# A change to a kernel

A Trainium2 kernel in Tile. Each change is traced through the code before it is run; then its result is given, and at the end why.

## The inputs

From the reference program:

~~~python
D_MODEL = 1024
BATCH = 1
SEQ = 1024
DEPTH = 1
CHUNK = 64
N_META = 16
Q_BLOCK = 128
N_PAD = Q_BLOCK - N_META
PREFIX = N_PAD + N_META
MIX_WIDTH = D_MODEL
RET_HEADS = 4
RET_DV = (MIX_WIDTH // 2) // RET_HEADS
RET_DK = RET_DV // 2
FOX_HEADS = 8
FOX_DH = (MIX_WIDTH // 2) // FOX_HEADS
D_FF = 2816
CONV_W = 3
ROPE_BASE = 10000.0
EPS = 1e-6
NEG = -1e30
RET_QK = RET_HEADS * RET_DK
RET_V = RET_HEADS * RET_DV
FOX_W = FOX_HEADS * FOX_DH
SPLIT_POINTS = (RET_QK, 2 * RET_QK, 2 * RET_QK + RET_V, 2 * RET_QK + 2 * RET_V,
                2 * RET_QK + 2 * RET_V + FOX_W, 2 * RET_QK + 2 * RET_V + 2 * FOX_W,
                2 * RET_QK + 2 * RET_V + 3 * FOX_W)
IN_WIDTH = 2 * RET_QK + 2 * RET_V + 3 * FOX_W + FOX_HEADS
kernel_name = "hymba_retention_fox_convffn_block"
_drawn_inputs = setup_inputs
def setup_inputs(seed: int = 0) -> dict:
    key = jax.random.key(seed)
    ks = jax.random.split(key, 13)
    f32 = jnp.float32
    return {
        "x": jax.random.normal(ks[0], (BATCH, SEQ, D_MODEL), f32),
        "meta_tokens": jax.random.normal(ks[1], (N_META, D_MODEL), f32),
        "attn_norm_g": 1.0 + 0.02 * jax.random.normal(ks[2], (DEPTH, D_MODEL), f32),
        "w_in": jax.random.normal(ks[3], (DEPTH, D_MODEL, IN_WIDTH), f32) * D_MODEL ** -0.5,
        "fox_forget_b": jax.random.uniform(ks[4], (DEPTH, FOX_HEADS), f32, 1.0, 5.0),
        "ret_norm_g": 1.0 + 0.02 * jax.random.normal(ks[5], (DEPTH, RET_V), f32),
        "w_out": jax.random.normal(ks[6], (DEPTH, MIX_WIDTH, D_MODEL), f32) * MIX_WIDTH ** -0.5,
        "ffn_norm_g": 1.0 + 0.02 * jax.random.normal(ks[7], (DEPTH, D_MODEL), f32),
        "w_up": jax.random.normal(ks[8], (DEPTH, D_MODEL, 2 * D_FF), f32) * D_MODEL ** -0.5,
        "conv_w": jax.random.normal(ks[9], (DEPTH, CONV_W, D_FF), f32) * CONV_W ** -0.5,
        "conv_b": 0.02 * jax.random.normal(ks[10], (DEPTH, D_FF), f32),
        "w_down": jax.random.normal(ks[11], (DEPTH, D_FF, D_MODEL), f32) * D_FF ** -0.5,
        "final_norm_g": 1.0 + 0.02 * jax.random.normal(ks[12], (D_MODEL,), f32),
    }
def setup_inputs(seed=0):
    import zlib
    import numpy as np
    out = dict(_drawn_inputs(seed))
    spreads = {}
    factors = {'attn_norm_g': 2.919,
     'ret_norm_g': 6.514,
     'ffn_norm_g': 4.136,
     'conv_b': 6.086,
     'final_norm_g': 2.891}
    for name, (base, spread) in spreads.items():
        noise = np.random.default_rng([zlib.crc32(name.encode()), seed]).standard_normal(out[name].shape)
        drawn = base * np.exp(spread * noise) if base else spread * noise
        out[name] = __import__('jax').numpy.asarray(drawn.astype(out[name].dtype))
    for name, factor in factors.items():
        out[name] = (out[name] * factor).astype(out[name].dtype)
    return out
~~~

## The kernel

This version passes the check below. Parts that the changes do not touch are left out, as marked.

~~~python
from contextlib import ExitStack, nullcontext
import numpy as np
import concourse.bass as bass
import concourse.tile as tile
from concourse import mybir
from concourse.bass import bass_isa
from concourse._compat import with_exitstack
F32 = mybir.dt.float32
F32R = mybir.dt.float32r
AF = mybir.ActivationFunctionType
ALU = mybir.AluOpType
PSUM = bass.MemoryType.PSUM
DRAM = bass.MemoryType.DRAM
P = 128
NM = 16
NF = 1024
NT = NM + NF
Q0 = 14
NQ = NT - Q0
KT = 8
NH_R = 4
NH_F = 8
NFT = 22
EPS = 1e-6
NEG = -1e30
CH_Q = [(0, 342), (342, 342), (684, 342)]
CX_T = [(0, 272), (272, 256), (528, 256), (784, 256)]
CX_Q = [(0, 258), (258, 256), (514, 256), (770, 256)]
TT = [(0, NM)] + [(NM + P * j, P) for j in range(8)]
QTILES = [(Q0, NM - Q0)] + [(NM + P * j, P) for j in range(8)]
KTILES = [(P * j, min(P, NT - P * j)) for j in range(9)]
S_AG, S_FG, S_LG, S_RG = 0, 8, 16, 24
S_CW, S_CB, S_FB, S_END = 28, 94, 116, 124
FX = {}
# ... lines 35 to 42 left out
RVW = [520, 512]
CHUNKS = [(14, 242), (256, 256), (512, 256), (768, 272)]
CW = 272
XG = [0, NM + 256, NM+512, NM+768, NT]
XT = [0, 3, 5, 7, 9]
RVE = "dve"
GL = [0, 0, 1, 1]
W1 = [1, 1, 1, 1, 1, 1, 1, 1]
XB = 4
RV = 3
LW = [[max(0, q + n - max(q, P * j)) for j in range(9) if P * j < q + n] for q, n in CHUNKS]
GRP = 2
RA, SR = 3, (6, 7, 9, 10)
NATIVE = (2, 3)
NA = 6
NB_ = 0
RB = 2
AHEAD = 1
ND = CHUNKS[3][0] - Q0
GP = 3
WARM = 9
WAB = 2
W0P = 3
NM_ = 2
SCALE = [[], [], [0, 1], [4, 5]]
SC6 = 1
SCP = 0
FIN = 1
FCH = [(0, 512), (512, 256), (768, 256)]
SU, SPR = 3, 6
FO = ((15, 0, 0), (16, 0, 1), (18, 0, 2), (20, 0, 3), (22, 0, 4))
FP = ((16, 0, 6), (19, 0, 7))
FD = ((0, 5), (1, 0), (1, 1))
@with_exitstack
def tile_hymba_block(ctx, tc, xt, xn, wrv0, wrv1, wft, wout, wup, wdn, small, cst, rope, dtab, out):
    nc = tc.nc
    act, dve, pool, pe, sp = nc.scalar, nc.vector, nc.gpsimd, nc.tensor, nc.sync
    def f(t):
        return t.bitcast(F32)
    def mk(es, name, bufs=1, **kw):
        return es.enter_context(tc.tile_pool(name=name, bufs=bufs, reuse_waits="tile", **kw))
    cp = mk(ctx, "const")
    dr = ctx.enter_context(tc.tile_pool(name="dram", bufs=1, space=DRAM))
# ... lines 86 to 90 left out
    mix_d = [dr.tile([P, NQ], F32, name=f"mix{k}") for k in range(KT)]
    def bank(pl):
        n = names[id(pl)]
        return pl.tile([P, 512], F32, tag=n, name=n)
    sm = cp.tile([P, S_END], F32, name="sm")
    idf = cp.tile([P, P], F32, name="idf")
    idr = cp.tile([P, P], F32R, name="idr")
    ones = cp.tile([P, 1], F32, name="ones")
    epsc = cp.tile([P, 1], F32, name="epsc")
    msk = cp.tile([P, P], F32R, name="msk")
    c_d = dr.tile([3, 9 * NH_F * P], F32, name="c_d")
    rts = [cp.tile([P, 9], F32, name=f"rts{i}") for i in range(len(XG) - 1)]
    r9 = cp.tile([P, 9], F32, name="r9")
    rT = cp.tile([9, P], F32, name="rT")
    def split(hi, lo, src, eng_lo):
        act.copy(hi, src)
        eng_lo.tensor_tensor(lo, src, f(hi), op=ALU.subtract)
# ... lines 108 to 110 left out
    def xbuf(ci, name):
        return xp.tile([P, KT * 272 if ci == 0 else 2 * NQ], F32R, tag="x0" if ci == 0 else "xc", name=name,
                       bufs=2 if ci == 0 else 6)
    xc = [[xbuf(ci, f"x{e}{ci}")[:, :KT * (b - a)].rearrange("p (k n) -> p k n", k=KT) for e in "hl"]
          for ci, (a, b) in enumerate(zip(XG, XG[1:]))]
    def X(e, k, a, n):
        ci = max(i for i in range(4) if XG[i] <= a)
        return xc[ci][e][:, k, a - XG[ci]:a - XG[ci] + n]
    wb = ExitStack()
    wf = mk(wb, "wf", 2)
    rb = wf.tile([P, NT], F32, name="rb", bufs=1)
    wge = ExitStack()
    wg = mk(wge, "wg", 2)
    def stage(nm, dt=F32):
        return sp_.tile([P, NT], dt, tag="st", name=nm)
    def load_ft(name, eng_lo, after=None):
        off = FX[name]
        hs, ls = [], []
        for half in range(2):
            raw = wf.tile([P, 512], F32, tag="raw", name="f_raw", bufs=RB)
            with tc.issue_after(after.ins) if after is not None else nullcontext():
                sp.dma_start(raw, wft[:, off + half * 512:off + (half + 1) * 512])
            h = wg.tile([P, 4, P], F32R, tag="fh", name="f_hi")
            l = wg.tile([P, 4, P], F32R, tag="fl", name="f_lo")
# ... lines 135 to 138 left out
    def proj_t(unit, chunks, t0):
        hs, ls = unit
        pss = []
        for a, n in chunks:
            pss.append(bank(pj)[:, :n])
            for k in range(KT):
                w_h, w_l = hs[k // 4][:, k % 4, :], ls[k // 4][:, k % 4, :]
                for i, (w_, e) in enumerate(((w_h, 0), (w_h, 1), (w_l, 0))):
                    pe.matmul(pss[-1], lhsT=w_, rhs=X(e, k, t0 + a, n),
                              start=(k == 0 and i == 0), stop=(k == KT - 1 and i == 2))
            yield pss[-1], (a, n)
    def proj_n(wt, k, ps, t0, c0, w):
        w_h, w_l = wt[k]
        x_h, x_l = X(0, k, t0, P), X(1, k, t0, P)
        pe.matmul(ps[:, :w], lhsT=x_h, rhs=w_h[:, c0:c0 + w], start=(k == 0), stop=False)
        pe.matmul(ps[:, :w], lhsT=x_h, rhs=w_l[:, c0:c0 + w], start=False, stop=False)
        pe.matmul(ps[:, :w], lhsT=x_l, rhs=w_h[:, c0:c0 + w], start=False, stop=(k == KT - 1))
    def load_rv(p, wr, pool_, k):
        w = RVW[p]
        raw = pool_.tile([P, 520], F32, tag="raw", name="rv_raw", bufs=RV)
        sp.dma_start(raw[:, :w], (wrv0, wrv1)[p][:, k * w:(k + 1) * w])
        h = wr.tile([P, 520], F32R, tag="rh", name="rv_hi", bufs=8)
        l = wr.tile([P, 520], F32R, tag="rl", name="rv_lo", bufs=8)
        split(h[:, :w], l[:, :w], raw[:, :w], (dve if RVE == "dve" or (RVE == "mix" and k % 2) else pool) if p == 0 else (dve, pool)[W1[k]])
        return h, l
    def forget_gates(bb, z):
        n = 9 * NH_F
        zf = z.rearrange("p a b -> p (a b)")
        t1, t2, t3, t4 = [bb.tile([P, n], F32, tag=f"fg{i}", name=f"fg{i}") for i in range(4)]
# ... lines 168 to 180 left out
        tri = bb.tile([P, 2 * P], F32, tag="tri", name="tri")
# ... lines 182 to 185 left out
        cs = bb.tile([P, n], F32, tag="fg3", name="cs")
        cp_ = bb.tile([P, n], F32, tag="fg1", name="cp")
        dve.tensor_scalar(cs, ps[:, :n], -1.0, None, op0=ALU.mult)
        dve.tensor_copy(cp_, ps[:, n:2 * n])
        for j in range(1, 8):
            c = slice(NH_F * j, NH_F * (j + 1))
            dve.tensor_tensor(cp_[:, c], cp_[:, c], cp_[:, NH_F * (j - 1):NH_F * j], op=ALU.add)
        dve.tensor_tensor(cs[:, NH_F:], cs[:, NH_F:], cp_[:, :n - NH_F], op=ALU.subtract)
        pst = bank(pq)
        ct = bb.tile([P, 2 * P], F32, tag="tri", name="ct")
        for i in range(3):
            c_ = bb.tile([P, n], F32R, tag="fg0", name="cpc")
# ... lines 198 to 204 left out
    sq_d = [dr.tile([P, NQ], F32, name=f"sq{s}") for s in range(2)]
    def head_sum(h, rs_, sq, c_):
        pool.partition_all_reduce(rs_, sq, P, bass_isa.ReduceOp.add)
        sp.dma_start(ro_d[h][:, c_], rs_[0:1, :])
    def retention(p, wt, ps_first):
        rw = RVW[p] - 256
        ots = [gp.tile([P, NQ], F32, tag="g", name="ot") for _ in range(2)]
        dts = []
        for s in range(2):
            dt = bk.tile([P, 514], F32, tag="dt", name="dt", bufs=2)
            sp.dma_start(dt, dtab[2 * p + s])
            dts.append(dt)
        rss = [bb.tile([P, P], F32, tag="rs", name="rs", bufs=2) for _ in range(2)]
        r2s = [None, None]
        if p == 0:
            z = bk.tile([P, 9, NH_F], F32, tag="z", name="z")
            pool.memset(z, 200.0)
        ev = [0]
        for b in range(4):
# ... lines 224 to 230 left out
            for j in js:
                t0, r = TT[j]
                tb = bk.tile([P, 384], F32, tag="ropet", name="ropet", bufs=3)
# ... lines 234 to 240 left out
                y = bk.tile([P, 4, 2, 32], F32, tag="ry", name="ry", bufs=2)
# ... lines 242 to 247 left out
                t1 = bk.tile([P, 4, 2, 32], F32, tag="rt1", name="rt1", bufs=2)
                t2 = bk.tile([P, 4, 2, 32], F32, tag="rt2", name="rt2", bufs=2)
# ... lines 250 to 254 left out
                nq = bk.tile([P, 384], F32R, tag="nq", name="nq", bufs=4)
                nk = bk.tile([P, 4, 64], F32R, tag="nk", name="nk", bufs=5)
# ... lines 257 to 264 left out
            for nm in ("ka", "qa", "ql", "kb", "qb"):
                if nm != "ql":
                    ops[nm] = bk.tile([P, CW], F32R, tag=nm, name=nm, bufs=2)
                def src(j, r):
                    nkf = nks[j].rearrange("p a b -> p (a b)")
                    return {"ka": nkf[:r, 0:P], "kb": nkf[:r, P:256], "qa": nqs[j][:r, 0:P],
                            "qb": nqs[j][:r, P:256], "ql": nqs[j][:r, 256:384]}[nm]
# ... lines 272 to 283 left out
            for j in js:
# ... lines 285 to 291 left out
                vn = bk.tile([P, 2, 2, P], F32R, tag="vn", name="vn", bufs=5)
# ... lines 293 to 298 left out
            for s in range(2):
# ... lines 300 to 304 left out
                for (j, q_) in keys:
# ... lines 306 to 311 left out
                    sf = bb.tile([P, 258], F32, tag="sf", name="sf", bufs=2)
                    sh = bb.tile([P, 258], F32R, tag="sh", name="sh", bufs=3)
                    sl = bb.tile([P, 258], F32R, tag="sl", name="sl", bufs=3)
# ... lines 315 to 335 left out
                if b < 3:
# ... lines 337 to 342 left out
                    R = rss[s]
                    tmp = bb.tile([P, P], F32, tag="rtmp", name="rtmp", bufs=1)
# ... lines 345 to 352 left out
                    r2 = bb.tile([P, P], F32R, tag=f"r2{s}", name="r2", bufs=2)
# ... lines 354 to 358 left out
        def fin():
            for s in range(2):
                h = 2 * p + s
                sq = bb.tile([P, NQ], F32, tag="rsq", name="rsq") if p == 0 else stage("rsq")[:, :NQ]
                act.activation(sq, ots[s], AF.Square)
                if p == 1:
                    sqs.append(sq)
                    sp.dma_start(mix_d[h], ots[s])
                else:
                    sp.dma_start(sq_d[s], sq)
            if p == 0:
                forget_gates(bb, z)
# ... lines 371 to 376 left out
    qz = [[bk.tile([P, CW], F32R, name=f"qz{i}{s}") for s in range(2)] for i in range(2)]
# ... lines 378 to 380 left out
    warm = cp.tile([P, 1], F32, name="warm")
# ... lines 382 to 384 left out
    XW = max(b - a for a, b in zip(XG, XG[1:]))
    lx = []
    wt0 = []
    zt = xsp.tile([P, 640], F32R, name="zt")
# ... lines 389 to 398 left out
    def load_x(k, gi):
        c0, c1 = XG[gi], XG[gi + 1]
        n = c1 - c0
        xs = xsp.tile([P, XW], F32, tag="xs", name="xs", bufs=XB)[:, :n]
        lx.append(sp.dma_start(xs, xt[:, k * NT + c0:k * NT + c1]))
        if gi == 0:
            wt0.append(load_rv(0, wr, xsp, k))
        g = sm[:, S_AG + k:S_AG + k + 1]
        act.activation(xc[gi][0][:, k, :], xs, AF.Copy, scale=g)
        dve.scalar_tensor_tensor(xc[gi][1][:, k, :], xs, g, f(xc[gi][0])[:, k, :], op0=ALU.mult, op1=ALU.subtract)
    def rt_cols(gi):
        tiles = TT[XT[gi]:XT[gi + 1]]
        n = len(tiles)
        r_ = rts[gi][:, XT[gi]:XT[gi] + n]
        for i, (t0, r) in enumerate(tiles):
            xr = xsp.tile([P, 1024], F32, tag="xr", name="xr", bufs=2)
            lx.append(sp.dma_start(xr[:r], xn[t0:t0 + r, :]))
            act.activation(xr[:r], xr[:r], AF.Square, accum_out=r_[:r, i:i + 1])
        act.activation(r_, r_, AF.Sqrt, bias=epsc, scale=1.0 / 1024)
        dve.reciprocal(r_, r_)
# ... lines 419 to 437 left out
    ro_d = [dr.tile([1, NQ], F32, name=f"ro{h}") for h in range(4)]
    def norms():
        for i, r in enumerate(rts):
            dve.tensor_copy(r9[:, XT[i]:XT[i + 1]], r[:, XT[i]:XT[i + 1]])
        rb_d = dr.tile([1, NT], F32, name="rb_d")
        ps = bank(pv)
        pe.transpose(ps[:9, :P], r9, idf)
        act.copy(rT, ps[:9, :P])
        sp.dma_start(rb_d[:, 0:NM], rT[0:1, 0:NM])
        sp.dma_start(rb_d[:, NM:].rearrange("o (j p) -> (o j) p", p=P), rT[1:9, :])
        sp.dma_start(rb, rb_d.to_broadcast([P, NT]))
# ... lines 449 to 451 left out
    mixg_d = [dr.tile([P, NQ], F32, name=f"mixg{h}") for h in range(7)]
    def gate(h, gt, o, late=False):
        for ps, (a, n) in proj_t(load_ft(f"rg{h}", (dve, pool)[GL[h]], lx[-1] if h == 0 else None), CX_Q, Q0):
            dve.tensor_tensor(gt[:, a:a + n], ps, rb[:, Q0 + a:Q0 + a + n], op=ALU.mult)
        act.activation(gt, gt, AF.Silu)
        if late:
            sp.dma_start(o, ro_d[h].to_broadcast([P, NQ]))
            dve.tensor_tensor(gt, gt, o, op=ALU.mult)
            sp.dma_start(o, mix_d[h])
        dve.scalar_tensor_tensor(gt, gt, sm[:, S_RG + h:S_RG + h + 1], o, op0=ALU.mult, op1=ALU.mult)
        sp.dma_start(mixg_d[h] if late else mix_d[h], gt)
    EARLY = 6
    units_w = ["fq0", "fk0", "fv0", "fq1", "fk1", "fv1", "rg2", "fq2", "fk2", "fv2", "rg3", "fq3", "fk3", "fv3"] + [f"wo{d}" for d in range(KT)]
    raws, wts, qst, kst = {}, {}, {}, {}
    def w_dma(u):
        if u < len(units_w):
            nm = units_w[u]
            src = wout[int(nm[2])] if nm[:2] == "wo" else wft[:, FX[nm]:FX[nm] + KT * P]
            raws[u] = []
            for hf in range(2):
                n = (NA - 4) * P if nm[:2] == "wo" and int(nm[2]) < EARLY and hf else 512
                raw = wf.tile([P, 512], F32, tag="raw", name="f_raw", bufs=RB)
                sp.dma_start(raw[:, :n], src[:, hf * 512:hf * 512 + n])
                raws[u].append((raw, n // P))
# ... lines 476 to 491 left out
    fp = mk(fa, "fp", 1, side="right")
# ... lines 493 to 495 left out
    HS = (slice(0, 64), slice(64, P))
    m7 = []
    k1, kB, q1, qB, qm = [[fp.tile([P, NT], F32R, name=f"{n}{s}") for s in range(2)]
# ... lines 499 to 506 left out
    va = [(fq, fp)[i].tile([P, 9, 4, 64], F32R, name=f"va{i}") for i in range(2)]
    acc = fp.tile([P, NQ], F32, name="acc")
    onr = fp.tile([P, P], F32R, name="onr")
    pool.memset(f(onr), 1.0)
    mxs = [fp.tile([P, 9, 3], F32, name=f"mx{i}") for i in range(2)]
    for t in mxs:
        pool.memset(t, NEG)
    rs_d = [dr.tile([1, NQ], F32, name=f"rs{i}") for i in range(2)]
    md = [dr.tile([2, 9 * P], F32, name=f"md{i}") for i in range(2)]
    def w_split(u):
        if u < len(units_w):
            wts[u] = []
            for raw, n in raws.pop(u):
                h = wg.tile([P, 4, P], F32R, tag="fh", name="f_hi")
                l = wg.tile([P, 4, P], F32R, tag="fl", name="f_lo")
                split(h[:, :n], l[:, :n], raw.rearrange("p (a b) -> p a b", b=P)[:, :n], dve)
                wts[u].append((h, l))
    def v_tiles(vst, p, g0, g1):
        T = bank(pT)
        for j in range(g0, g1):
            r = KTILES[j][1]
            pe.transpose(T[:r, (j - g0) * P:(j - g0 + 1) * P], vst[:, P * j:P * j + r], idf)
        for a, b, r in ((g0, min(g1, 8), P), (8, g1, NT - 8 * P)):
            if a < b:
                src = T[:r, (a - g0) * P:(b - g0) * P].rearrange("p (j s e) -> p j s e", s=2, e=64)
                hi, lo = va[p % 2][:r, a:b, 0::3, :], va[p % 2][:r, a:b, 1:3, :]
                act.copy(hi, src)
                dve.tensor_tensor(lo, src, f(hi), op=ALU.subtract)
    def gate_tail(h, gt):
        o = stage("aux")[:, :NQ]
        act.activation(gt, gt, AF.Silu)
        sp.dma_start(o, ro_d[h].to_broadcast([P, NQ]))
        def step1():
            dve.tensor_tensor(gt, gt, o, op=ALU.mult)
            sp.dma_start(o, mix_d[h])
        def step2():
            dve.scalar_tensor_tensor(gt, gt, sm[:, S_RG + h:S_RG + h + 1], o, op0=ALU.mult, op1=ALU.mult)
            sp.dma_start(mixg_d[h], gt)
        return [lambda: None, step1, lambda: None, step2]
    VT = ((0, 2), (2, 4), (4, 6), (6, 9))
    mt = {}
    def dense():
        late, c = [], 0
        def add(*x):
            nonlocal c
            if not late:
                c = 0
            late.extend(x)
        def tick():
            nonlocal c
            c += 1
            if late and c >= late[0][0]:
                late.pop(0)[1]()
                c = 0
        for u, nm in enumerate(units_w):
# ... lines 562 to 567 left out
            if kind in ("fq", "fk"):
                st = fq.tile([P, NT], F32, tag=kind, name=kind)
# ... lines 570 to 606 left out
    def prep_k(h):
        p, s = divmod(h, 2)
        h_, o_ = HS[s], HS[1 - s]
        prep_c(h)
        act.copy(kB[s][h_], kst[p][h_])
        dve.tensor_tensor(k1[s][o_], kst[p][h_], f(kB[s])[h_], op=ALU.subtract)
        dup[0] = sp.dma_start(f(k1[s])[h_], f(kB[s])[h_])
    def prep_c(h):
        s = h % 2
        o = 64 - 64 * s
        cd = c_d.rearrange("i (j h p) -> i j h p", h=NH_F, p=P)
        sp.dma_start(f(kB[s])[o:o + 3, 0:NM], cd[:, 0, h, 0:NM])
        sp.dma_start(f(kB[s])[o:o + 3, NM:].rearrange("i (j p) -> i j p", p=P), cd[:, 1:9, h, :])
    def prep_q(h):
        p, s = divmod(h, 2)
        h_, o_ = HS[s], HS[1 - s]
        c = slice(Q0, NT)
        act.copy(q1[s][h_, c], qst[p][h_, c])
        sp.dma_start(f(qm[s])[h_, c], f(q1[s])[h_, c])
        dve.tensor_tensor(qB[s][h_, c], qst[p][h_, c], f(q1[s])[h_, c], op=ALU.subtract)
        dup[0] = sp.dma_start(f(q1[s])[o_, c], f(q1[s])[h_, c])
# ... lines 628 to 643 left out
    def max_end(h):
        s = h % 2
        mf = fp.tile([P, 9], F32, tag="mf", name="mf", bufs=2)
        dve.tensor_reduce(mf, mxs[s], axis=mybir.AxisListType.X, op=ALU.max)
        m2 = fp.tile([P, 2, 9], F32R, tag="m2", name="m2", bufs=2)
        dve.tensor_scalar(m2[:, 0, :], mf, -1.0, None, op0=ALU.mult)
        dve.scalar_tensor_tensor(m2[:, 1, :], mf, -1.0, f(m2)[:, 0, :], op0=ALU.mult, op1=ALU.subtract)
        return m2
    def max_rows(h, m2):
        s = h % 2
        T = bank(pT)
        pe.transpose(T[:18, :P], f(m2).rearrange("p a b -> p (a b)"), idf)
        mr = fp.tile([18, P], F32, tag="mr", name="mr", bufs=1)
        act.copy(mr, T[:18, :P])
        sp.dma_start(md[s].rearrange("i (j p) -> (i j) p", p=P), mr)
        o = 64 - 64 * s + 3
        sp.dma_start(f(qB[s])[o:o + 2, Q0:NM], md[s][:, 0:NM - Q0])
        dup[0] = sp.dma_start(f(qB[s])[o:o + 2, NM:NT], md[s][:, P:P + NF])
    def head_units(h):
# ... lines 663 to 676 left out
        return us
    units = [u for h in range(NH_F) for u in head_units(h)]
    NU = len(units) // NH_F
    pt, po_ = {}, {}
    def part_s(t):
        h, ci, parts = units[t]
        s = h % 2
        ps = bank(pS)
        pf = fp.tile([P, 512], F32, tag="pf", name="pf", bufs=3)
        P2 = fp.tile([P, 2, 512], F32R, tag="P2", name="P2", bufs=4)
# ... lines 687 to 704 left out
        for x, (i, q0, n, off) in enumerate(parts):
            r = KTILES[i][1]
            A, B = acc[:r, q0 - Q0:q0 - Q0 + n], pf[:r, off:off + n]
# ... lines 708 to 716 left out
        pt[t] = (P2, pf, spans)
    def ends(t):
        return t < len(units) and (t + 1 == len(units) or units[t + 1][:2] != units[t][:2])
    ahl = {}
    def out_tile(h):
        if h not in o_t:
            o_t[h] = fp.tile([P, NQ], F32, tag="o", name="o", bufs=2)
        return o_t[h]
    def sum_a(t):
        qs, n = CHUNKS[units[t][1]]
        ahl[t] = fp.tile([P, 2, CW], F32R, tag="ahl", name="ahl", bufs=2)
        split(ahl[t][:, 0, :n], ahl[t][:, 1, :n], acc[:, qs - Q0:qs - Q0 + n], pool)
    def sum_b(t):
        h, ci, _ = units[t]
        s = h % 2
        qs, n = CHUNKS[ci]
        c = slice(qs - Q0, qs - Q0 + n)
        o = out_tile(h)
        T = bank(pT)[:, :n]
        if h == NH_F - 1:
            pe.matmul(T, lhsT=f(onr), rhs=acc[:, c], start=True, stop=True)
            dve.reciprocal(o[HS[s], c], T[HS[s]])
            return
        hl = ahl.pop(t)
        pe.matmul(T, lhsT=onr, rhs=hl[:, 0, :n], start=True, stop=False)
        pe.matmul(T, lhsT=onr, rhs=hl[:, 1, :n], start=False, stop=True)
        row = 64 - 64 * s
        act.copy(o[row:row + 1, c], T[row:row + 1])
        if ci == 3:
            sp.dma_start(rs_d[s], o[row:row + 1, :])
            sr = fp.tile([P, 9], F32, tag="sr", name="sr", bufs=2)
            sp.dma_start(sr[:114], rs_d[s].rearrange("o (p c) -> (o p) c", c=9))
            srs[h] = sr
    def part_d(t):
        P2, pf, spans = pt[t]
        for r, a, b in spans:
            dve.tensor_tensor(P2[:r, 1, a:b], pf[:r, a:b], f(P2)[:r, 0, a:b], op=ALU.subtract)
    o_t = {}
    def part_v(t):
        h, ci, parts = units[t]
        p, s = divmod(h, 2)
        qs, qn = CHUNKS[ci]
        P2 = pt.pop(t)[0]
        last_u = t + 1 == len(units) or units[t + 1][:2] != (h, ci)
        if (h, ci) not in po_:
            po_[h, ci] = bank(pO)
        po = po_[h, ci]
        for x, (i, q0, n, off) in enumerate(parts):
            r = KTILES[i][1]
            v_ = va[p % 2][:r, i, 2 * s:2 * s + 2, :].rearrange("p a b -> p (a b)")
            fin = last_u and x == len(parts) - 1
            for e in range(2):
                pe.matmul(po[:, q0 - qs:qn], lhsT=v_, rhs=P2[:r, e, off:off + n],
                          start=(i == 0 and e == 0), stop=(fin and e == 1))
        if not last_u:
            return
        h_, o_ = HS[s], HS[1 - s]
        o = out_tile(h)
        c = slice(qs - Q0, qs - Q0 + qn)
        if h == NH_F - 1:
            act.copy(acc[h_, c], po[o_, :qn])
            dve.tensor_tensor(acc[h_, c], po[h_, :qn], acc[h_, c], op=ALU.add)
            dve.tensor_tensor(acc[h_, c], acc[h_, c], o[h_, c], op=ALU.mult)
            act.copy(m7[0][h_, c], acc[h_, c])
            dve.tensor_tensor(m7[1][h_, c], acc[h_, c], f(m7[0])[h_, c], op=ALU.subtract)
            return
        act.copy(o[h_, c], po[o_, :qn])
        evac.append(lambda: dve.tensor_tensor(o[h_, c], po[h_, :qn], o[h_, c], op=ALU.add))
    srs, evac = {}, []
    def norm1(h):
        s = h % 2
        o, sr = o_t[h], srs.pop(h)
        dve.reciprocal(sr[:114], sr[:114])
        sp.dma_start(rs_d[s].rearrange("o (p c) -> (o p) c", c=9), sr[:114])
        rc = stage("rc")[:, :NQ] if wA[0] is None else wA[0].tile([P, NQ], F32, tag="rc", name="rc", bufs=1)
        sp.dma_start(rc[HS[s]], rs_d[s].to_broadcast([64, NQ]))
        o_t[h] = (o, rc)
    def norm2(h):
        p, s = divmod(h, 2)
        h_ = HS[s]
        o, rc = o_t.pop(h)
        dve.tensor_tensor(o[h_], o[h_], rc[h_], op=ALU.mult)
        if p < 3:
            sp.dma_start(mixg_d[4 + p][h_, :], o[h_])
        else:
            act.copy(m7[0][h_], o[h_])
            dve.tensor_tensor(m7[1][h_], o[h_], f(m7[0])[h_], op=ALU.subtract)
    srow = []
    def head_rstds():
        t = fp.tile([P, NQ], F32, tag="o", name="rst", bufs=2)[:114, :36]
        for h in range(4):
            sp.dma_start(t[:, 9 * h:9 * h + 9], ro_d[h].rearrange("o (p c) -> (o p) c", c=9))
        act.activation(t, t, AF.Sqrt, bias=epsc[:114], scale=1.0 / P)
        dve.reciprocal(t, t)
        for h in range(4):
            sp.dma_start(ro_d[h].rearrange("o (p c) -> (o p) c", c=9), t[:, 9 * h:9 * h + 9])
    def scale_rows(k, hf):
        t = stage("srow")
        c_ = slice(hf * NQ // 2, (hf + 1) * NQ // 2)
        raw, rc = t[:, :NQ // 2], t[:, NQ // 2:NQ]
        with tc.issue_after(dup[0].ins):
            sp.dma_start(raw, mix_d[k][:, c_])
        with tc.issue_after(dup[0].ins):
            sp.dma_start(rc, ro_d[k][:, c_].to_broadcast([P, NQ // 2]))
        pool.tensor_tensor(raw, raw, rc, op=ALU.mult)
        return lambda: sp.dma_start(mixg_d[k][:, c_], raw)
    def load_m(k, m):
        raw = f(m)[:, 1, :]
        with tc.issue_after(dup[0].ins):
            sp.dma_start(raw, mixg_d[k])
    def split_m(k):
        m = mt[k]
        split(m[:, 0, :], m[:, 1, :], f(m)[:, 1, :], pool if k < NA else dve)
    hres = [dr.tile([P, NQ], F32, name=f"hres{d}") for d in range(EARLY)]
    hst = {}
    def h_load(d):
        if d < EARLY:
            hst[d] = stage("hst")[:, :NQ] if wA[0] is None else wA[0].tile([P, NQ], F32, tag="hst", name="hst", bufs=3)
            sp.dma_start(hst[d], xt[:, d * NT + Q0:(d + 1) * NT])
    def fill(u0):
        pss = {}
        def part(d, ci, ks, first, stop):
            if first:
                pss[ci] = bank(pj)
            ps, (a, n) = pss[ci], CH_Q[ci]
            for k in ks:
                w_h, w_l = (t[:, k % 4, :] for t in wts[u0 + d][k // 4])
                for i, (w_, hl) in enumerate(((w_h, 0), (w_h, 1), (w_l, 0))):
                    pe.matmul(ps[:, :n], lhsT=w_, rhs=mt[k][:, hl, a:a + n],
                              start=(first and k == ks[0] and i == 0), stop=(stop and k == ks[-1] and i == 2))
                    yield 160
            if stop:
                dve.tensor_tensor(hst[d][:, a:a + n], ps[:, :n], hst[d][:, a:a + n], op=ALU.add)
        h_load(0)
        w_dma(u0 + 1)
        for d in range(EARLY):
            h_load(d + 1)
            if d == 0:
                split_m(4)
                yield from part(d, 0, range(4), True, False)
                split_m(5)
                yield from part(d, 1, range(4), True, False)
                yield from part(d, 0, range(4, 6), False, True)
                yield from part(d, 1, range(4, 6), False, True)
            else:
                yield from part(d, 0, range(6), True, True)
                w_split(u0 + d + 1)
                w_dma(u0 + d + 2)
                yield from part(d, 1, range(6), True, True)
            if d == 0:
                w_split(u0 + d + 1)
                w_dma(u0 + d + 2)
            yield from part(d, 2, range(6), True, True)
            sp.dma_start(hres[d], hst[d])
        w_split(u0 + EARLY + 1)
    wA, wb_done = [None], [False]
    ENG = {mybir.EngineType.PE, mybir.EngineType.DVE, mybir.EngineType.Activation, mybir.EngineType.Pool}
    LAG = 3
    so = ExitStack()
    dn = dense()
    done = [0]
    def run(upto):
        while done[0] < upto:
            c = next(dn, 0)
            if c == 0:
                done[0] = 1 << 60
            done[0] += c
    U = KT * 9 * 160
    V = U
    F = EARLY * 9 * NA * 160
    END = 11 * U + 3 * U + F + 2400
    g0 = 3 * U + U // 2
    GOAL = [g0 + (END - g0) * h // 8 for h in range(8)] + [1 << 50]
    for h, u in ((1, 5), (2, 6), (3, 9), (4, 10), (5, 13)):
        GOAL[h] = max(GOAL[h], u * U + 1)
    for h, u in ((2, 7), (4, 11)):
        GOAL[h] = min(GOAL[h], u * U)
    SPLIT = (4, 4, 5, 5, 6, 7, 8, 8, 9)
    with tc.manual_schedule(engines=ENG):
        for s_ in range(2):
            rs_ = fp.tile([P, NQ], F32, tag="o", name="rss", bufs=2)
            head_sum(2 + s_, rs_, sqs[s_], slice(0, NQ))
        for x in range(6):
            t = f(fp.tile([P, 2, 512], F32R, tag="P2", name="sqp", bufs=4))
            c_ = slice(x % 3 * 342, x % 3 * 342 + 342)
            sp.dma_start(t[:, 0, :342], sq_d[x // 3][:, c_])
            head_sum(x // 3, t[:, 1, :342], t[:, 0, :342], c_)
        w_split(0)
        run(U + 161)
        prep_q(0)
        run(2 * U + 1)
        prep_k(0)
        for j in range(9):
            run(2 * U + V * (j + 5) // 15)
            max_step(0, j)
        run(2 * U + V * 14 // 15)
        m2 = max_end(0)
        prep_k(1)
        prep_q(1)
        run(2 * U + V + 1 + U // 8)
        max_rows(0, m2)
        run(GOAL[0])
        for t in range(len(units) + LAG):
            h, at = divmod(t, NU)
            if h < 7:
                want = GOAL[h] + (GOAL[h + 1] - GOAL[h]) * (at + 1) // NU
            else:
                want = GOAL[7] + (END - GOAL[7]) * (t - 7 * NU + 1) // (NU + LAG)
            run((done[0] + want) // 2)
            if h == 0 and at == RA:
                head_rstds()
            if h == 0 and at - 2 in SR:
                srow.pop(0)()
            if h == 0 and at in SR:
                srow.append(scale_rows(*divmod(SR.index(at), 2)))
            if h == 6 and at == 4:
                fqs.close()
                wA[0] = mk(fqs, "wA", side="right")
            if h == 6 and at == 4:
                m7 += [mt[7][:, 0, :], mt[7][:, 1, :]]
            if h == 6 and at == 12:
                load_m(6, mt[6])
            if h == 7 and at == 4:
                split_m(6)
            if t < len(units):
                part_s(t)
            if 0 <= t - 1 < len(units):
                part_d(t - 1)
            while evac:
                evac.pop(0)()
            if ends(t - 1) and units[t - 1][0] < NH_F - 1:
                sum_a(t - 1)
            if 0 < h and at == 6:
                norm1(h - 1)
            if 0 < h and at == 10:
                norm2(h - 1)
            if t < len(units):
                if h < 7:
                    if at == 0 and h > 0:
                        prep_q(h + 1)
                    if at == 1 and h > 0:
                        prep_k(h + 1)
                    for j in range(9):
                        if SPLIT[j] == at:
                            max_step(h + 1, j)
                    if at == SPLIT[8]:
                        m2 = max_end(h + 1)
                    if at == SPLIT[8] + 1:
                        max_rows(h + 1, m2)
            run(want)
            if t >= 2 and ends(t - 2):
                sum_b(t - 2)
            if t - LAG >= 0:
                part_v(t - LAG)
        run(1 << 50)
    fqs.close()
    fa.close()
    ef.close()
    pj = mk(ctx, "psj", 3, space=PSUM)
    pq = mk(ctx, "psq", 3, space=PSUM)
    pv = mk(ctx, "psv", 2, space=PSUM)
    names.update({id(pj): "psj", id(pq): "psq", id(pv): "psv"})
    hr_ = mk(ctx, "hr", side="right")
    H = [hr_.tile([P, NQ], F32, name=f"H{d}") for d in range(KT)]
    fh = ExitStack()
    hp = mk(fh, "hp", side="right")
    hss = [hp.tile([P, 2, NQ], F32R, name=f"hs{d}") for d in range(KT)]
    wo = mk(fh, "wo", side="right")
    acc2 = stage("acc2")[:, :NQ]
    ORD = (6, 0, 1, 7, 2, 3, 4, 5)
    EB = [d for d in ORD if d < EARLY]
    CK = (KT - NA) * P
    def load_w(d):
        raw = wo.tile([P, CK], F32, tag="eraw", name="wo_raw", bufs=2)
        sp.dma_start(raw, wout[d][:, NA * P:])
        wh = wo.tile([P, CK], F32R, tag="eh", name="wo_h", bufs=4)
        wl = wo.tile([P, CK], F32R, tag="el", name="wo_l", bufs=4)
        split(wh, wl, raw, pool)
        return wh, wl
    def rest_mm(di, d, w):
        pss = [bank(pj if di % 2 == 0 else pq) for _ in CH_Q]
        k0 = NA if d < EARLY else 0
        for k in range(k0, KT):
            if d < EARLY:
                w_h, w_l = (w_[:, (k - NA) * P:(k - NA + 1) * P] for w_ in w)
            else:
                w_h, w_l = (w_[:, k % 4, :] for w_ in w[k // 4])
            for i, (w_, hl) in enumerate(((w_h, 0), (w_h, 1), (w_l, 0))):
                for ps, (a, n) in zip(pss, CH_Q):
                    pe.matmul(ps[:, :n], lhsT=w_, rhs=mt[k][:, hl, a:a + n],
                              start=(k == k0 and i == 0), stop=(k == KT - 1 and i == 2))
        return pss
    def rest_h(d, pss):
        for ps, (a, n) in zip(pss, CH_Q):
            dve.tensor_tensor(H[d][:, a:a + n], ps[:, :n], H[d][:, a:a + n], op=ALU.add)
        act.activation(hss[d][:, 0, :], H[d], AF.Copy, scale=sm[:, S_FG + d:S_FG + d + 1])
    def rest_l(d):
        dve.scalar_tensor_tensor(hss[d][:, 1, :], H[d], sm[:, S_FG + d:S_FG + d + 1], f(hss[d])[:, 0, :],
                                 op0=ALU.mult, op1=ALU.subtract)
    def rest_s(d, di):
        if d == ORD[0]:
            act.activation(acc2, H[d], AF.Square)
        else:
            sq = (stage("sq3") if di < 3 else fw.tile([P, NT], F32, tag="sq", name="sq3", bufs=3))[:, :NQ]
            act.activation(sq, H[d], AF.Square)
            dve.tensor_tensor(acc2, acc2, sq, op=ALU.add)
    def up_w(ft):
        hs, ls = {}, {}
        for half in (1, 0):
            raw = wu.tile([P, 1024], F32, tag="raw", name="u_raw", bufs=2)
            h = wu.tile([P, 4, 2, P], F32R, tag="uh", name="u_hi")
            l = wu.tile([P, 4, 2, P], F32R, tag="ul", name="u_lo")
            sp.dma_start(raw, wup[ft, :, half * 1024:(half + 1) * 1024])
            split(h.rearrange("p a b c -> p (a b c)"), l.rearrange("p a b c -> p (a b c)"), raw, pool)
            hs[half], ls[half] = h, l
            if ft == 0:
                yield
        yield hs, ls
    KO = (4, 5, 6, 7, 0, 1, 2, 3)
    def up_mm(w, ab, pss, chunks, t0, order=KO):
        hs, ls = w
        for ki, k in enumerate(order):
            wh_, wl_ = hs[k // 4][:, k % 4, ab, :], ls[k // 4][:, k % 4, ab, :]
            for i, (w_, hl) in enumerate(((wh_, 0), (wh_, 1), (wl_, 0))):
                for ps, (a, n) in zip(pss, chunks):
                    pe.matmul(ps[:, :n], lhsT=w_, rhs=hss[k][:, hl, t0 + a:t0 + a + n],
                              start=(ki == 0 and i == 0), stop=(ki == KT - 1 and i == 2))
    ew = {}
    with tc.manual_schedule(engines=ENG):
        for d in ORD:
            sp.dma_start(H[d], hres[d] if d < EARLY else xt[:, d * NT + Q0:(d + 1) * NT])
        for d in EB[:4]:
            ew[d] = load_w(d)
        for di, d in enumerate(ORD):
            pss = rest_mm(di, d, ew.pop(d) if d < EARLY else wts[units_w.index(f"wo{d}")])
            rest_h(d, pss)
            if di:
                rest_l(ORD[di - 1])
                if di < 4:
                    rest_s(ORD[di - 1], di - 1)
            if d in EB[:2]:
                ew[EB[EB.index(d) + 4]] = load_w(EB[EB.index(d) + 4])
            if d == 7:
                wb.close()
                wu = mk(fh, "wu", 2, side="right")
                w0 = up_w(0)
            if di in (4, 5):
                next(w0)
        rest_l(ORD[-1])
        pa0 = [bank(pj) for _ in CH_Q]
        w0 = next(w0)
        wa.close()
        fw = mk(ctx, "fw")
        rb2 = fw.tile([P, NQ], F32, name="rb2")
        on = fw.tile([P, P], F32, name="on")
        pool.memset(on, 1.0)
        for di, d in enumerate(ORD):
            if di > 2:
                rest_s(d, di)
        up_mm(w0, 0, pa0, CH_Q, 0, ORD)
        for a, n in CH_Q:
            ps = bank(pq)
            pe.matmul(ps[:, :n], lhsT=on, rhs=acc2[:, a:a + n], start=True, stop=True)
            act.activation(rb2[:, a:a + n], ps[:, :n], AF.Sqrt, bias=epsc, scale=1.0 / 1024)
            dve.reciprocal(rb2[:, a:a + n], rb2[:, a:a + n])
    def up(ft):
        if ft == 0:
            w, pa = w0, pa0
        else:
            w = next(up_w(ft))
            pa = [bank(pj) for _ in CH_Q]
            up_mm(w, 0, pa, CH_Q, 0)
        at = fw.tile([P, NQ], F32, tag="at", name="at")
        for ps, (a, n) in zip(pa, CH_Q):
            if ft:
                dve.tensor_tensor(at[:, a:a + n], ps[:, :n], rb2[:, a:a + n], op=ALU.mult)
            else:
                act.copy(at[:, a:a + n], ps[:, :n])
        if ft == 0:
            dve.tensor_tensor(at, at, rb2, op=ALU.mult)
        cw = [sm[:, S_CW + 22 * i + ft:S_CW + 22 * i + ft + 1] for i in range(3)]
        ca = fw.tile([P, NF], F32, tag="ca", name="ca")
        act.activation(ca, at[:, 0:NF], AF.Copy, scale=cw[0])
        dve.scalar_tensor_tensor(ca, at[:, 1:1 + NF], cw[1], ca, op0=ALU.mult, op1=ALU.add)
        dve.scalar_tensor_tensor(ca, at[:, 2:2 + NF], cw[2], ca, op0=ALU.mult, op1=ALU.add)
        act.activation(ca, ca, AF.Silu, bias=sm[:, S_CB + ft:S_CB + ft + 1])
        chb = [(0, 512), (512, 512)]
        pb = [bank(pv) for _ in chb]
        up_mm(w, 1, pb, chb, 2)
        bt = fw.tile([P, NF], F32, tag="bt", name="bt")
        for ps, (a, n) in zip(pb, chb):
            dve.tensor_tensor(bt[:, a:a + n], ps[:, :n], rb2[:, 2 + a:2 + a + n], op=ALU.mult)
        dve.tensor_tensor(bt, bt, ca, op=ALU.mult)
        u = fw.tile([P, 2, NF], F32R, tag="u", name="u", bufs=2)
        act.copy(u[:, 0, :], bt)
        dve.tensor_tensor(u[:, 1, :], bt, f(u)[:, 0, :], op=ALU.subtract)
        wraw = fw.tile([P, 1024], F32, tag="draw", name="d_raw")
        sp.dma_start(wraw, wdn[ft])
        wh = fw.tile([P, 1024], F32R, tag="dh", name="d_hi", bufs=2)
        wl = fw.tile([P, 1024], F32R, tag="dl", name="d_lo", bufs=2)
        split(wh, wl, wraw, pool)
        return u, wh, wl
    def down_mm(ps, st, n, c0, d, first, stop):
        u, wh, wl = st
        w_h, w_l = wh[:, d * P:(d + 1) * P], wl[:, d * P:(d + 1) * P]
        pe.matmul(ps[:, :n], lhsT=w_h, rhs=u[:, 0, c0:c0 + n], start=first, stop=False)
        pe.matmul(ps[:, :n], lhsT=w_h, rhs=u[:, 1, c0:c0 + n], start=False, stop=False)
        pe.matmul(ps[:, :n], lhsT=w_l, rhs=u[:, 0, c0:c0 + n], start=False, stop=stop)
    def down_h(ps, c0, n, d):
        hsl = H[d][:, 2 + c0:2 + c0 + n]
        dve.tensor_tensor(hsl, hsl, ps[:, :n], op=ALU.add)
    def down(st, c0, n, d):
        ps = bank(pq)
        down_mm(ps, st, n, c0, d, True, True)
        down_h(ps, c0, n, d)
    prev = []
    for ft in range(NFT):
        prev.append(up(ft))
        if 0 < ft < NFT - 1:
            for d in range(KT):
                for c0 in (0, 512):
                    down(prev[0], c0, 512, d)
            prev.pop(0)
    fh.close()
    es = mk(ctx, "es", 2, side="right")
    acs, prs, prb, fos, fr, left, late = {}, {}, {}, {}, {}, {}, {}
    def square(ci, d):
        c0, n = FCH[ci]
        hsl = H[d][:, 2 + c0:2 + c0 + n]
        x = ci, d // 4
        if d % 4 == 0:
            acs[x] = es.tile([P, 512], F32, tag="ac", name="ac3", bufs=4)[:, :n]
            act.activation(acs[x], hsl, AF.Square)
        else:
            sq = es.tile([P, 512], F32, tag="sq4", name="sq4", bufs=4)[:, :n]
            act.activation(sq, hsl, AF.Square)
            if d < 4:
                pool.tensor_tensor(acs[x], acs[x], sq, op=ALU.add)
            else:
                late[ci, d] = sq
    def late_add(t):
        if divmod(t, 8) in late:
            x = acs[t // 8, 1]
            dve.tensor_tensor(x, x, late.pop(divmod(t, 8)), op=ALU.add)
    def sums(ci):
        m = FCH[ci][1] // P
        parts = [acs[ci, 0], acs[ci, 1]] + [late[x] for x in sorted(late) if x[0] == ci]
        fr[ci] = es.tile([P, 4], F32, tag="fr", name="fr", bufs=3)[:, :m]
        pss = [bank(pj) for _ in range(m if ci == 2 else 1)]
        if ci == 2:
            cols = [ps[:, :1] for ps in pss]
            todo = [(e, j) for e in range(len(parts)) for j in range(m)]
        else:
# ... lines 1170 to 1176 left out
    def spread(ci):
        dve.reciprocal(fr[ci], fr[ci])
        n = FCH[ci][1]
        prs[ci] = bank(pv)[:, :n]
        dgs = []
        for j in range(n // P):
            dgs.append(es.tile([P, P], F32, tag="dg", name="dg", bufs=4))
            if ci == 2 and j == 0:
                dve.tensor_scalar(dgs[-1], idf, fr[ci][:, j:j + 1], None, op0=ALU.mult)
            else:
                act.activation(dgs[-1], idf, AF.Copy, scale=fr[ci][:, j:j + 1])
        return dgs
    def spread_mm(ci, dgs):
        for j, dg in enumerate(dgs):
            pe.matmul(prs[ci][:, j * P:(j + 1) * P], lhsT=on, rhs=dg, start=True, stop=True)
    def fo_tile(ci, d):
        n = FCH[ci][1]
        m = 512 // n
        if (ci, d // m) not in fos:
            fos[ci, d // m] = es.tile([P, m, n], F32, tag=f"fo{n}", name="fo", bufs=8)
        return fos[ci, d // m][:, d % m, :]
    def fo_store(ci, d):
        c0, n = FCH[ci]
        m = 512 // n
        b = d // m
        left[ci, b] = left.get((ci, b), m) - 1
        if not left[ci, b]:
            sp.dma_start(out[b * m * P:(b + 1) * m * P, c0:c0 + n].rearrange("(a p) n -> p a n", p=P), fos[ci, b])
    def fo_dve(ci, d):
        c0, n = FCH[ci]
        dve.scalar_tensor_tensor(fo_tile(ci, d), H[d][:, 2 + c0:2 + c0 + n], sm[:, S_LG + d:S_LG + d + 1], prs[ci],
                                 op0=ALU.mult, op1=ALU.mult)
        fo_store(ci, d)
    def fo_act(ci, d):
        c0, n = FCH[ci]
        if ci not in prb:
            prb[ci] = es.tile([P, 512], F32, tag="prs", name="prs")[:, :n]
            act.copy(prb[ci], prs[ci])
        act.activation(fo_tile(ci, d), H[d][:, 2 + c0:2 + c0 + n], AF.Copy, scale=sm[:, S_LG + d:S_LG + d + 1])
    def fo_pool(ci, d):
        ot = fo_tile(ci, d)
        pool.tensor_tensor(ot, ot, prb[ci], op=ALU.mult)
        fo_store(ci, d)
# ... lines 1220 to 1292 left out
        same = (k // 64) == (q // 64)
# ... lines 1294 to 1302 left out
def _pack(inputs):
# ... lines 1304 to 1306 left out
    W = a["w_in"][0]
# ... lines 1308 to 1324 left out
def kernel(**inputs):
    import concourse.bacc as _bacc
    from concourse.bass_utils import run_bass_kernel_spmd as _run
    nc = _bacc.Bacc("TRN2", target_bir_lowering=False, num_devices=1)
    arrays = _pack(inputs)
    args = [nc.dram_tensor(n, v.shape, mybir.dt.from_np(v.dtype), kind="ExternalInput").ap() for n, v in arrays.items()]
    o = nc.dram_tensor("out_0_dram", (NF, NF), F32, kind="ExternalOutput").ap()
    with tile.TileContext(nc, schedule_with_timeline_sim=True) as tc:
        tile_hymba_block(tc, *args, o)
    r = _run(nc, [arrays], core_ids=[0])
    got = r.results[0]["out_0_dram"]
    return np.ascontiguousarray(got.T).reshape(1, NF, NF)
~~~

## The check

Each version is built for the chip and then run in the instruction-level simulator with its race detector on. The run must end, and the outputs must be finite and agree with the reference within bounds. A version can fail by a data race, a semaphore race, a deadlock, NaN or inf, wrong values, a read of memory that it has not written, or a refusal by the build. The simulator fills memory that was never written with NaN and refuses most reads of bytes that still belong to an earlier tile. Tile gives a tile its slot at its first write; tiles of one tag take their slots in the order in which the code first writes them, while other ready work may be reordered; a deadlock over slots is found when the kernel is built.

## Change 1, to the kernel above

~~~diff
--- before.py
+++ after.py
@@ -964,8 +964,10 @@
                     if at == SPLIT[8] + 1:
                         max_rows(h + 1, m2)
             run(want)
-            if t >= 2 and ends(t - 2):
+            if t >= 2 and ends(t - 2) and units[t - 2][0] == NH_F - 1:
                 sum_b(t - 2)
+            if t >= 3 and ends(t - 3) and units[t - 3][0] < NH_F - 1:
+                sum_b(t - 3)
             if t - LAG >= 0:
                 part_v(t - LAG)
         run(1 << 50)
~~~

### Trace

1. The only hunk is in the unit loop, after `run(want)`.
 - The `t-2` call of `sum_b` gains `units[t - 2][0] == NH_F - 1`, so it now serves head 7 only.
 - A new `t-3` call serves heads 0 to 6, so their `sum_b` runs one trip later, still before `part_v(t - LAG)`.
 - Touched: tag `ahl` (2 slots), tag `o` (2 slots), `bank(pT)`, `rs_d`, tag `sr` (2 slots), `srs`, `o_t`. No shape changes.

2. Unit numbering. `head_units` is left out. The widths from `CHUNKS` and `KTILES` are 370, 896, 1408 and 2064 columns per chunk. A unit holds at most 512 (`pf` is `[P, 512]`), so chunk 1 needs at least 2 units, chunk 2 at least 3 and chunk 3 at least 5. `at == 12` must occur for `load_m(6, mt[6])`, so NU is at least 13. Whole parts packed greedily give 1+2+3+7 = 13, with ends at 0, 2, 5, 12; these serve as the example.

3. Does `ahl` with `bufs=2` overflow? `sum_a(t - 1)` allocates one trip after an end, and `hl = ahl.pop(t)` now follows three trips after it.
 - Head 0: allocate at t=1; allocate at t=3, with unit 0's still live, so 2; pop unit 0 later at t=3; pop unit 2 at t=5; allocate at t=6; pop at t=8.
 - Head boundary: unit 12 allocated at t=13, unit 13 at t=14 (2 live), pop 12 at t=15, allocate unit 15 at t=16 (13 and 15 live), pop 13 at t=16.
 - Three live would need ends on three consecutive units, hence chunk 1 in a single unit. 896 columns exceed 512, so this is excluded for any packing.

4. Is the content of `ahl` still the right sum? `sum_a` stays at t-1 and copies `acc` there. `sum_b` reads only the copy for heads below 7, so later rewrites of `acc` by `part_s` do not matter.

5. Head 7 reads `acc` directly: `rhs=acc[:, c]`. Its trip remains t-2, e.g. unit 91 at t=93, while `act.copy(acc[h_, c], ...)` in `part_v` comes at t=94. The reciprocal is needed there as `o[h_, c]`; it is written at t=93.

6. Tag `o` ordering at the start. Before, `o_t[0]` was made at t=2 and `rst` at t=3 (`RA` = 3). Now `head_rstds()` runs at t=3 ahead of `sum_b(0)`, so the order is rss, rss, rst, `o_t[0]`. Can a cycle arise?
 - `rst` first waits for the first `rss`, released after its store to `ro_d[2]`. Its loads read `ro_d`, fed by earlier Pool reductions.
 - `o_t[0]` first write is `act.copy(o[row:row+1, c], ...)`, behind the ACT Sqrt on `rst` in program order. It needs the second `rss`, released by `head_sum(3)`.
 - Nothing for `rst` depends on `o_t[0]`. No cycle forms.

7. Later heads: `out_tile(h)` is now made at at=3, while `o_t[h-1]` lives until `norm2(h - 1)` at at=10. At h=1, t=16, `rst` has long finished. Two live at most. At t=93 the code calls `sum_b(91)` before `sum_b(90)`: it makes `o_t[7]` with `o_t[6]` live and `o_t[5]` popped at head 6, at=10. Two slots suffice.

8. Does `norm1` find its row? `srs[h] = sr` comes from chunk 3's `sum_b`, now at next-head at=2, and `srs.pop(h)` is at at=6. For head 6 it is t=93 against t=97. `out_tile(h)` at at=2 still returns a tile, since the tuple replaces it only in `norm1`. All four chunks of row `64 - 64*s` are written before `sp.dma_start(rs_d[s], o[row:row+1, :])`. `part_v` writes the other half, `HS[s]`. `rs_d[s]` and `sr` are both reused two heads later, past their readers.

9. `bank(pT)`: every visible user (`sum_b`, `max_rows`, `v_tiles`) fills and drains its bank inside one plain call. The swap of order with them leaves no bank held across calls. `max_step` is left out; it is also a plain call, not a generator. Each pair of `sum_b` matmuls has its own `start=True` and `stop=True`, so accumulation is untouched by neighbours in other banks.

10. Bounds of the loop: t reaches len(units)+2, so t-2 may equal len(units), where `ends` returns False and short-circuits the index. The t-3 index is at most len(units)-1, head 7, which was served at t-2. Each end is served exactly once. `fqs.close()` at head 6 frees nothing that `sum_b` reads, as `onr`, `ahl` and `o` are in `fp`.

11. Weighing: no fault found. The riskiest new access is the second `ahl` slot held longer; the two-unit minimum of chunk 1 together with `hl = ahl.pop(t)` at t-3 closes it. The `o` reordering around `rst` comes next and closes in step 6. The forecast is a pass.

Verdict before the run: it passes the check (chance of passing: 93 in 100).

### Result

The version passed the check.

## Why change 1 passed

A near version deadlocked:

~~~text
DeadlockException: Deadlock detected!
Tile psT_5294 (needed by I-5295, InstMatmult from kernel.py::741) is waiting for a slot of tag 'psT' (without tag= or offset=, a tile's tag is its name) of pool 'psT' (bufs=1); all of that tag's slots are held by psT_5286.
Tile f_raw_5688 (needed by I-5689, InstDMACopy from kernel.py::474) is waiting for a slot of tag 'raw' of pool 'wf' (bufs=2); all of that tag's slots are held by f_raw_5389, f_raw_5391.
Tile ahl_5278 (needed by I-5279, InstTensorCopy from kernel.py::106) is waiting for a slot of tag 'ahl' (without tag= or offset=, a tile's tag is its name) of pool 'fp' (bufs=2); all of that tag's slots are held by ahl_5160, ahl_5193.
[cut]
~~~

From that version to this one:

~~~diff
--- before.py
+++ after.py
@@ -967,6 +967,6 @@
             if t >= 2 and ends(t - 2) and units[t - 2][0] == NH_F - 1:
                 sum_b(t - 2)
-            if t >= 4 and ends(t - 4) and units[t - 4][0] < NH_F - 1:
-                sum_b(t - 4)
+            if t >= 3 and ends(t - 3) and units[t - 3][0] < NH_F - 1:
+                sum_b(t - 3)
             if t - LAG >= 0:
                 part_v(t - LAG)
~~~

The risk is tag `ahl` with `bufs=2`. `sum_a(t - 1)` takes a slot one trip after a chunk end. The matmuls in `sum_b` that follow `hl = ahl.pop(t)` are its last readers, and within a trip `sum_a` stands before `sum_b`. With `sum_b(t - 3)`, a third live tile would need ends on three consecutive units. Chunks 1, 2 and 3 have 896, 1408 and 2064 columns against the 512 of `pf`, so each takes at least two units and this cannot happen.

In the 13-unit packing that the printed widths suggest (ends at 0, 2, 5, 12), the slots for units 12 and 13 are taken at t=13 and t=14. Unit 12's is given up at t=15, and unit 15 takes it at t=16.

The near version's `sum_b(t - 4)` moves unit 12's last read to t=16, after unit 15's `sum_a` in the same trip. The third tile then waits on a reader placed behind it in the code. The message shows this state: `ahl_5278` waits while `ahl_5160` and `ahl_5193` hold both slots. The wait on `psT` is a link of the cycle: I-5295 is at line 741, the first matmul after `hl = ahl.pop(t)`, and so the reader that the third tile needs, and it waits for the one `psT` slot. The holder `psT_5286` is probably drained by an ACT copy queued behind the blocked copy into `ahl_5278`; that instruction is not shown. The wait on `raw` is likely a consequence. The slot count comes from the code, and the deadlock from the message.

On a chip. No chip run of this version is shown, and a pass in the simulator leaves that open.

The trace in hindsight. The forecast was right, and step 3 decided it: its allocate and pop trips recount correctly, and three live tiles do need three consecutive ends. The widths 370, 896, 1408 and 2064 in step 2 recount too. One inference in step 3 is too narrow: three consecutive ends need not involve chunk 1, since those of chunks 2, 3 and 0 would need chunk 3 in a single unit. Its 2064 columns exclude that too, so the conclusion stands. The result settles the doubt over tag `o` in step 6, where `rst` now comes before `o_t[0]`: the build found no slot cycle. The unit numbers rest on a guessed packing, since `head_units` is left out, but step 3's bound holds for any packing of at most 512 columns. Step 9 rests on the left-out `max_step` being a plain call.

To carry over. When a consumer is moved a trip later in a manually ordered loop, count the tiles of its tag live at each allocation, including across head boundaries where short chunks end close together, with the order inside the trip taken into account.
